# A change to a kernel

A Trainium2 kernel in Tile for eight cores. Each change is traced through the code before it is run; then its result is given, and at the end why.

## The inputs

From the reference program:

~~~python
D_MODEL = 1024
BATCH = 1
SEQ = 512
DEPTH = 2
CHUNK = 64
Q_BLOCK = 128
MEM_LEN = 256
BRANCH_D = D_MODEL // 2
N_BRANCH = 3
CONV_D = BRANCH_D
CONV_K = 31
DIFF_HEADS = 4
DIFF_DH = D_MODEL // 16
DIFF_VD = 2 * DIFF_DH
DIFF_D = DIFF_HEADS * DIFF_VD
GMLP_D = BRANCH_D
GMLP_GROUPS = 4
GMLP_GD = GMLP_D // GMLP_GROUPS
GMLP_CHUNK = 128
N_REL_BUCKETS = 32
REL_MAX_DIST = 128
XATTN_HEADS = 4
XATTN_DH = D_MODEL // 8
XATTN_D = XATTN_HEADS * XATTN_DH
D_FF = 2816
FFN_K = 3
EPS = 1e-6
NEG_INF = -1e30
COL_A = 2 * CONV_D
COL_QK = DIFF_HEADS * 2 * DIFF_DH
COL_V = DIFF_D
COL_C = 2 * GMLP_D
COL_G = N_BRANCH * D_MODEL
IN_COLS = COL_A + 2 * COL_QK + COL_V + COL_C + COL_G
SPLITS = (COL_A, COL_A + COL_QK, COL_A + 2 * COL_QK, COL_A + 2 * COL_QK + COL_V, COL_A + 2 * COL_QK + COL_V + COL_C)
kernel_name = 'hybrid_chunk_causal_encoder'
~~~

The reference program's inputs, by name, type and shape, before any split over the cores:

~~~text
x: bfloat16 [1, 512, 1024]
mem: bfloat16 [1, 256, 1024]
rel_bias: bfloat16 [32, 4]
norm_mix_g: bfloat16 [2, 1024]
w_in: bfloat16 [2, 1024, 6656]
gate_b: bfloat16 [2, 3, 1024]
conv_w: bfloat16 [2, 31, 512]
conv_b: bfloat16 [2, 512]
conv_ln_g: bfloat16 [2, 512]
conv_ln_b: bfloat16 [2, 512]
lam_q1: bfloat16 [2, 64]
lam_k1: bfloat16 [2, 64]
lam_q2: bfloat16 [2, 64]
lam_k2: bfloat16 [2, 64]
subln_g: bfloat16 [2, 128]
gmlp_ln_g: bfloat16 [2, 512]
gmlp_ln_b: bfloat16 [2, 512]
w_s: bfloat16 [2, 4, 128, 128]
b_s: bfloat16 [2, 4, 128]
w_br: bfloat16 [2, 3, 512, 1024]
w_out: bfloat16 [2, 1024, 1024]
norm_xattn_g: bfloat16 [2, 1024]
norm_mem_g: bfloat16 [2, 1024]
w_xq: bfloat16 [2, 1024, 512]
w_xkv: bfloat16 [2, 1024, 1024]
w_xo: bfloat16 [2, 512, 1024]
norm_ffn_g: bfloat16 [2, 1024]
w_up: bfloat16 [2, 1024, 5632]
ffn_conv_w: bfloat16 [2, 3, 5632]
ffn_conv_b: bfloat16 [2, 5632]
w_down: bfloat16 [2, 2816, 1024]
norm_final_g: bfloat16 [1024]
~~~

## The kernel

This version passes the check below. Parts that the changes do not touch are left out, as marked.

~~~python
import math
from contextlib import ExitStack
import numpy as np
import ml_dtypes
from concourse import mybir
import concourse.bass as bass
BF = mybir.dt.bfloat16
F32 = mybir.dt.float32
FH = mybir.dt.float16
AF = mybir.ActivationFunctionType
ALU = mybir.AluOpType
AX = mybir.AxisListType
G = [list(range(8))]
# ... lines 14 to 31 left out
def kernel(tc, ins, outs):
    nc = tc.nc
    bf = ml_dtypes.bfloat16
    pid = nc.partition_id()
# ... lines 36 to 42 left out
    oh_d = nc.inline_tensor(oh[0:32].astype(bf), name="c_b")
# ... lines 44 to 47 left out
    cm_d = nc.inline_tensor(cm.astype(bf), name="c_dyn")
    wvec_d = nc.dram_tensor("wvec_scratch", [1, 640], BF)
    dbg_n = [0]
    def dbg(name, ap):
        if DEBUG is None:
            return
        shape = list(ap.shape)
        t = nc.dram_tensor("dbg_" + name, shape, ap.dtype)
        DEBUG.append("dbg_" + name)
        nc.sync.dma_start(out=t[tuple(slice(None) for _ in shape)], in_=ap)
# ... lines 58 to 66 left out
    ):
        ld = nc.sync
        def mm_tile(shape=(128, 512)):
            return pm.tile(list(shape), F32, name="mm")
        def tr_tile(shape=(128, 512), dt=FH):
            return pt.tile(list(shape), dt, name="tr")
        def bcast_load(eng, tile_ap, src_ap, n):
            eng.dma_start(out=tile_ap, in_=src_ap.unsqueeze(0).to_broadcast([n] + list(src_ap.shape)))
        xb = cp.tile([128, 512], BF, name="xb")
# ... lines 76 to 79 left out
        warm = cp.tile([128, 1], F32, name="warm")
        nc.scalar.activation(out=warm[:], in_=mhalf[:, 0:1], func=AF.Exp)
        cA = cp.tile([128, 448], BF, name="cA")
        nc.sync.dma_start(out=cA[:], in_=cA_d[:, :])
        ident, flip, id2 = cA[:, 0:128], cA[:, 128:256], cA[:, 256:320]
        def gb_load(src, nm, eng):
            t = cp.tile([128, 2, 512], BF, name=nm)
# ... lines 87 to 97 stand in the diff
        def load_win_a(l):
            w = ins["w_in"][l]
            wqk = wp.tile([128, 8, 128], BF, name="wqk")
            ld.dma_start(out=wqk[:, :, 0:64], in_=kview(w[:, bass.ds(1024 + pid * 64, 64)]))
            ld.dma_start(out=wqk[:, :, 64:128], in_=kview(w[:, bass.ds(1536 + pid * 64, 64)]))
            W["wqk"] = wqk
        def load_wv(l):
            w = ins["w_in"][l]
# ... lines 106 to 119 left out
        def load_wc(l, which=(0, 1, 2, 3)):
            w = ins["w_in"][l]
            if which[0] == 0:
                wc_ = wp.tile([128, 8, 1024], BF, name="wc", tag="wc")
                W["wc"] = wc_
            for q in which:
                ld.dma_start(out=W["wc"][:, 2 * q:2 * q + 2, :], in_=kview(w[256 * q:256 * q + 256, 2560:3584]))
        def load_br(l, which=(2, 0, 1)):
            if which[0] == 2:
                wbr_ = wp.tile([128, 3, 4, 1024], BF, name="wbr", tag="wbr")
                W["br"] = wbr_
            wbr = W["br"]
            for i in which:
                for q in range(2):
                    ld.dma_start(out=wbr[:, i, 2 * q:2 * q + 2, :], in_=kview(ins["w_br"][l, i][256 * q:256 * q + 256, :]))
        def load_out(l):
            wout = wp.tile([128, 8, 1024], BF, name="wout")
# ... lines 137 to 139 left out
        def load_x(l):
            wxx = wp.tile([128, 8192], BF, name="wxx", tag="wc")
            wxq = wxx[:, 0:4096].rearrange("p (k f) -> p k f", k=8)
            wxo = wxx[:, 4096:8192].rearrange("p (k f) -> p k f", k=4)
# ... lines 144 to 160 left out
        def hold(ap):
            nc.sync.dma_start(out=scr[:], in_=ap)
        identh = cp.tile([128, 128], FH, name="identh")
# ... lines 164 to 172 left out
        ones = cp.tile([1, 128], BF, name="ones")
        nc.gpsimd.memset(ones[:], 1.0)
        def rstd_of(src, p, n, scale, eps):
            v = tp.tile([128, 4], F32, name="rv")
            nc.vector.tensor_scalar(out=v[:p, :n], in0=src, scalar1=scale, scalar2=eps, op0=ALU.mult, op1=ALU.add)
            r = tp.tile([128, 4], F32, name="rr")
            nc.gpsimd.tensor_tensor(out=r[:p, :n], in0=v[:p, :n], in1=mhalf[:p, :n], op=ALU.pow)
            return r
# ... lines 181 to 205 stand in the diff
                if q == 1 and mid is not None:
                    mid()
                trf = pt.tile([128, 256], F32, name="tr")
                for j in range(2):
                    nc.tensor.transpose(trf[:, 128 * j:128 * j + 128], h[:, 256 * q + 128 * j:256 * q + 128 * j + 128], identf[:])
                trs.append(trf)
            return trs
        def transp_and_rstd(h, ss):
# ... lines 214 to 229 stand in the diff
            for q in range(2):
                nc.vector.tensor_tensor(out=hs[:, 256 * q:256 * q + 256].rearrange("p (m t) -> p m t", m=4),
                                        in0=trf[q][:].rearrange("p (m t) -> p m t", m=4),
                                        in1=rbs[:].unsqueeze(1).to_broadcast([128, 4, 64]), op=ALU.mult)
            return hs
        def kt_of(m):
            return 4 * (m % 2) + m // 2
        def allgather(dst, src, pat="R p f -> S p R f"):
            with tc.collective(replica_groups=G, shared_outs=[dst], sems=1) as cc:
                inc = cc.remote_dma_broadcast_einops(dst, src, remote_sem=cc.sems[0], repeat=pat)
                cc.wait_inc(cc.sems[0], inc, acquire=[dst])
        def allgather_T(dst, src):
            sv = src[:].rearrange("p (m f) -> p m f", m=8)
            with tc.collective(replica_groups=G, shared_outs=[dst[:]], sems=2) as cc:
                incs = [cc.remote_dma_broadcast_einops(dst[:, 4 * q:4 * q + 4, :], sv[:, 4 * q:4 * q + 4, :], remote_sem=cc.sems[q],
                                                       repeat="R p m f -> S p m (R f)") for q in range(2)]
                for q in range(2):
                    cc.wait_inc(cc.sems[q], incs[q], acquire=[dst[:, 4 * q:4 * q + 4, :]])
        def alltoall(dst, src, pat="R p S f -> S p R f"):
            with tc.collective(replica_groups=G, shared_outs=[dst], sems=1) as cc:
                inc = cc.remote_dma_broadcast_einops(dst, src, remote_sem=cc.sems[0], rearrange=pat)
# ... lines 251 to 284 stand in the diff
            return t
        P_glg, P_glb = row_load("gmlp_ln_g", 128), row_load("gmlp_ln_b", 128)
        load_wg(0, (2,))
        wsl = ap_.tile([64, 8, 128], BF, name="wsl", tag="h2")
        nc.sync.dma_start(out=wsl[:], in_=ins["w_s"][:, :, bass.ds((pid % 2) * 64, 64), :].rearrange("l g t s -> t (l g) s"))
        bsl = cp.tile([1, 8, 64], BF, name="bsl")
        nc.sync.dma_start(out=bsl[:], in_=ins["b_s"][:, :, bass.ds((pid % 2) * 64, 64)].rearrange("l g t -> (l g) t").unsqueeze(0))
        lamt = ap_.tile([64, 4, 2, 64], BF, name="lamt", tag="hs3")
        for i, nm in enumerate(("lam_q1", "lam_q2", "lam_k1", "lam_k2")):
# ... lines 294 to 297 left out
        clr = cp.tile([16, 128], BF, name="clr")
        nc.sync.dma_start(out=clr[0:8, :], in_=ins["conv_ln_g"][:, :].rearrange("l (k p) -> (l k) p", p=128))
        nc.sync.dma_start(out=clr[8:16, :], in_=ins["conv_ln_b"][:, :].rearrange("l (k p) -> (l k) p", p=128))
        M = {}
        def load_mem():
            M["mgr"] = cp.tile([128, 2, 8], BF, name="mgr")
            nc.sync.dma_start(out=M["mgr"][:], in_=ins["norm_mem_g"][:, :].rearrange("l (p k) -> p l k", k=8))
            memr_ = ap_.tile([128, 2, 1024], BF, name="memr", tag="dR")
            M["memr"] = memr_[:]
            m0 = ap_.tile([128, 4096], BF, name="mem0", tag="kvR0")
            m1 = ap_.tile([128, 4096], BF, name="mem1", tag="kvR1")
            M["wkv"] = m0[:, 0:2048].rearrange("p (l k f) -> p l k f", l=2, k=8)
            M["T"] = m1[:, 0:2048].rearrange("p (k t) -> p k t", k=8)
            M["hi"] = [m[:, 2048:3072].rearrange("p (k f) -> p k f", k=8) for m in (m0, m1)]
            M["lo"] = [m[:, 3072:4096].rearrange("p (k f) -> p k f", k=8) for m in (m0, m1)]
            nc.sync.dma_start(out=M["memr"], in_=ins["mem"][0].rearrange("(a p) f -> p a f", p=128))
            for l in range(DEPTH):
                nc.sync.dma_start(out=M["wkv"][:, l, :, :], in_=ins["w_xkv"][l].rearrange("(p k) f -> p k f", k=8))
        mg = cp.tile([128, 16], F32, name="mg")
        mr = cp.tile([128, 2], F32, name="mr")
        def mem_T():
            memr = M["memr"]
            nc.vector.tensor_copy(out=mg[:], in_=M["mgr"][:].rearrange("p l k -> p (l k)"))
            mss = tp.tile([128, 2], F32, name="mss")
            mjunk = tp.tile([128, 1024], BF, name="mjunk", bufs=1, tag="mC")
# ... lines 323 to 325 left out
            for q in range(2):
                tr = pt.tile([128, 1024], BF, name="tr")
                for i in range(4):
                    for a in range(2):
                        nc.tensor.transpose(tr[:, 256 * i + 128 * a:256 * i + 128 * a + 128], memr[:, a, 4 * q + i::8], ident)
                nc.vector.tensor_copy(out=M["T"][:, 4 * q:4 * q + 4, :].rearrange("p k t -> p (k t)"), in_=tr[:])
            nc.vector.tensor_copy(out=mr[:], in_=mrr[:, 0:2])
        kvs = ap_.tile([128, 2, 512], FH, name="kvs")
        selt = cp.tile([128, 2], F32, name="selt")
        def mem_w(l):
            for k in range(8):
                nc.scalar.activation(out=M["hi"][l][:, k, :], in_=M["wkv"][:, l, k, :], func=AF.Copy, scale=mg[:, 8 * l + k:8 * l + k + 1])
                nc.vector.scalar_tensor_tensor(out=M["lo"][l][:, k, :], in0=M["wkv"][:, l, k, :], scalar=mg[:, 8 * l + k:8 * l + k + 1],
                                               in1=M["hi"][l][:, k, :], op0=ALU.mult, op1=ALU.subtract)
        def mem_kv_mm(l):
            pkv = mm_tile()
            for a in range(2):
                for hl, gw in enumerate((M["hi"][l], M["lo"][l])):
                    for k in range(8):
                        nc.tensor.matmul(pkv[:, 128 * a:128 * a + 128], lhsT=M["T"][:, k, 128 * a:128 * a + 128], rhs=gw[:, k, :],
                                         start=(hl + k == 0), stop=(hl + k == 8))
            tok = tp.tile([128, 256], F32, name="tok", tag="zT", bufs=1)
            for a in range(2):
                nc.vector.tensor_scalar(out=tok[:, 128 * a:128 * a + 128], in0=pkv[:, 128 * a:128 * a + 128], scalar1=mr[:, a:a + 1], scalar2=None, op0=ALU.mult)
            return tok
        def mem_kv_fin(l, tok):
            trk = pt.tile([128, 256], F32, name="tr")
# ... lines 353 to 360 left out
        def setup_wcol():
            tr = tr_tile(dt=BF)
# ... lines 363 to 371 left out
        def setup_gbias():
            tr = tr_tile(dt=BF)
# ... lines 374 to 377 left out
        def setup_ws():
            for l in range(DEPTH):
                tr = tr_tile(dt=BF)
# ... lines 381 to 386 left out
        def setup_lam():
            subg = cp.tile([128, 2], F32, name="subg")
            tr = tr_tile(dt=BF)
# ... lines 390 to 409 left out
        def setup_fc(fcr):
            fc = cp.tile([128, 6, 8], F32, name="fc")
            tr = tr_tile(dt=BF)
# ... lines 413 to 424 left out
        def gelu2(ps, out, shape):
# ... lines 426 to 431 left out
            th = tp.tile([128, 512], F32, name="gth", tag="fth")
# ... lines 433 to 435 left out
        for l in range(DEPTH):
# ... lines 437 to 442 left out
            cc = wcol_stack.enter_context(tc.collective(replica_groups=G, shared_outs=[cR[:], oR[:], gR[:]], sems=5))
            def exch(k, dst, src):
                inc = cc.remote_dma_broadcast_einops(dst, src, remote_sem=cc.sems[k], rearrange="R p S f -> S p R f")
                cc.wait_inc(cc.sems[k], inc, acquire=[dst])
# ... lines 447 to 455 left out
            def v_mm():
                v_ps = mm_tile()
                for m in range(8):
                    nc.tensor.matmul(v_ps[:], lhsT=hT[:, m, bass.ds((pid // 2) * 128, 128)], rhs=wc[:, kt_of(m), 512:1024], start=(m == 0), stop=(m == 7))
                return v_ps
            def v_gelu(v_ps):
                v2 = tp.tile([128, 512], F32, name="v2", bufs=1)
                gelu2(v_ps[:], v2[:], (128, 512))
                return v2
            def v_norm(v2):
                st = tp.tile([128, 6], F32, name="bst")
                nc.vector.bn_stats(out=st[:], in_=v2[:])
# ... lines 468 to 470 left out
                vh = tp.tile([128, 512], F32, name="vh", bufs=1)
                nc.vector.scalar_tensor_tensor(out=vh[:], in0=v2[:], scalar=mv[:, 0:1], in1=P_glg[:, l, :], op0=ALU.subtract, op1=ALU.mult)
                vn = tp.tile([128, 512], FH, name="vn", bufs=1)
                nc.vector.scalar_tensor_tensor(out=vn[:], in0=vh[:], scalar=r[:, 0:1], in1=P_glb[:, l, :], op0=ALU.mult, op1=ALU.add)
# ... lines 475 to 481 stand in the diff
            qT = ap_.tile([64, 512], FH, name="qT")
            kT = ap_.tile([64, 512], FH, name="kT")
            nc.scalar.activation(out=qT[:], in_=ps[0:64, :], func=AF.Identity, scale=0.125)
            nc.vector.tensor_copy(out=kT[:], in_=ps[64:128, :])
            ps = mm_tile()
            for m in range(8):
                nc.tensor.matmul(ps[:], lhsT=wa[:, kt_of(m), :], rhs=hT[:, m, :], start=(m == 0), stop=(m == 7))
# ... lines 489 to 502 left out
            def soft(i):
                n = 128 * (i + 1)
                s_ps = spss[i]
                nm = tp.tile([128, 1], F32, name="nmax")
                nc.vector.tensor_reduce(out=nm[:], in_=s_ps[:, 0:n], axis=AX.X, op=ALU.max, negate=True)
                pr = tp.tile([128, n], FH, name=f"prob{i}", bufs=1)
                nc.scalar.activation(out=pr[:], in_=s_ps[:, 0:n], func=AF.Exp, bias=nm[:], accum_out=sm[:, i:i + 1])
                prs[i] = pr
            def glu_part():
                nc.vector.scalar_tensor_tensor(out=glu[0:64, 30:542], in0=tb[:], scalar=1.0, in1=ps[0:64, :], op0=ALU.add, op1=ALU.mult)
                nc.vector.tensor_copy(out=glu[64:128, 29:541], in_=glu[0:64, 30:542])
            score(3)
            soft(3)
# ... lines 516 to 529 stand in the diff
                    nc.tensor.matmul(psv[:, 128 * t:128 * t + 128], lhsT=hT[:, m, 128 * t:128 * t + 128], rhs=wv[:, kt_of(m), :],
# ... lines 531 to 536 stand in the diff
                tr = tr_tile()
                for j in range(i + 1):
                    nc.tensor.transpose(tr[:, 128 * j:128 * j + 128], prs[i][:, 128 * j:128 * j + 128], identh[:])
                PTi = ap_.tile([128, i + 1, 128], FH, name=f"PT{i}")
                nc.vector.tensor_copy(out=PTi[:, 0:i + 1, :].rearrange("p a b -> p (a b)"), in_=tr[:, 0:n])
                PTs[i] = PTi
            c_ps = mm_tile()
# ... lines 544 to 555 left out
            o_ps = po.tile([128, 4, 128], F32, name="o_ps")
# ... lines 557 to 560 left out
            for hh in range(2):
                nc.vector.tensor_tensor(out=o_s[:, :, hh, :], in0=o_ps[64 * hh:64 * hh + 64, :, :],
                                        in1=ri[64 * hh:64 * hh + 64, :].unsqueeze(2).to_broadcast([64, 4, 128]), op=ALU.mult)
            exch(1, oR[:], o_s[:].rearrange("p i h v -> p (i h) v"))
            conv(3)
            c_s = ap_.tile([64, 4, 2, 64], FH, name="c_s")
            for hh in range(2):
# ... lines 568 to 576 stand in the diff
                subg, neglam = setup_lam()
                clc = cp.tile([128, 16], F32, name="clc")
                tr = tr_tile(dt=BF)
                nc.tensor.transpose(tr[:, 0:16], clr[:], ident[0:16, 0:16])
                nc.vector.tensor_copy(out=clc[:], in_=tr[:, 0:16])
            vn = v_norm(v2)
            gs = ap_.tile([128, 3, 8, 64], FH, name="gs")
            def gate(i):
                ps = mm_tile()
                for m in range(8):
                    nc.tensor.matmul(ps[:], lhsT=wg[:, i, kt_of(m), :], rhs=hT[:, m, :], start=(m == 0), stop=(m == 7))
                nc.scalar.activation(out=gs[:, i, :, :].rearrange("p s t -> p (s t)"), in_=ps[:], func=AF.Tanh, scale=0.5,
                                     bias=gbias[:, 3 * l + i:3 * l + i + 1])
                exch(2 + i, gR[:, i, :, :], gs[:, i, :, :])
            def sv_part():
                sv_ps = mm_tile()
                for g in range(4):
                    nc.tensor.matmul(sv_ps[:, 64 * g:64 * g + 64], lhsT=ones[:], rhs=bsl[:, 4 * l + g, :], start=True, stop=False)
                    nc.tensor.matmul(sv_ps[:, 64 * g:64 * g + 64], lhsT=vn[:, 128 * g:128 * g + 128], rhs=wsT[l][:, g, :], start=False, stop=True)
                ycT = ap_.tile([128, 4, 64], FH, name="ycT")
                nc.vector.tensor_tensor(out=ycT[:].rearrange("p a b -> p (a b)"), in0=sv_ps[:, 0:256], in1=u2[:], op=ALU.mult)
                dbg(f"yc{l}", ycT[:])
                return ycT
            gate(2)
            od = tp.tile([64, 4, 128], F32, name="od", bufs=1)
            o4 = oR[:].rearrange("p (h m) v -> p h m v", m=2)
            nc.vector.scalar_tensor_tensor(out=od[:], in0=o4[:, :, 1, :], scalar=neglam[:, l:l + 1], in1=o4[:, :, 0, :], op0=ALU.mult, op1=ALU.add)
            oss = tp.tile([64, 4], F32, name="oss")
# ... lines 605 to 612 stand in the diff
            mv = tp.tile([64, 2], F32, name="bmv2")
# ... lines 614 to 619 stand in the diff
            nc.vector.tensor_tensor(out=rdg[:], in0=identf[0:64, 0:64].unsqueeze(1).to_broadcast([64, 4, 64]),
# ... lines 621 to 628 stand in the diff
                G_x = gb_load(ins["norm_xattn_g"], "G_x", nc.sync)
                load_x(0)
                mem_T()
# ... lines 632 to 638 stand in the diff
                g_fin = cp.tile([128, 512], BF, name="g_fin")
                for h in range(2):
                    bcast_load(nc.sync, g_fin[64 * h:64 * h + 64, :], ins["norm_final_g"][512 * h:512 * h + 512], 64)
            wbr, wout = W["br"], W["out"]
            def br(i, yT):
                b_ps = mm_tile()
                for f in range(8):
                    for k in range(4):
                        nc.tensor.matmul(b_ps[:, 64 * f:64 * f + 64], lhsT=wbr[:, i, k, 128 * f:128 * f + 128], rhs=yT[:, k, :],
                                         start=(k == 0), stop=(k == 3))
                return b_ps
            def gmul(out, i, b_ps, q):
# ... lines 651 to 657 stand in the diff
            zT = tp.tile([128, 4, 64], F32, name="zT", bufs=1)
            thT = tp.tile([128, 4, 64], F32, name="thT", bufs=1)
            nc.vector.tensor_tensor(out=zT[:], in0=trz[:].rearrange("p (k t) -> p k t", k=4),
                                    in1=clc[:, 4 * l:4 * l + 4].unsqueeze(2).to_broadcast([128, 4, 64]), op=ALU.mult)
            nc.vector.tensor_tensor(out=zT[:], in0=zT[:], in1=clc[:, 8 + 4 * l:12 + 4 * l].unsqueeze(2).to_broadcast([128, 4, 64]), op=ALU.add)
            nc.scalar.activation(out=thT[:], in_=zT[:], func=AF.Tanh, scale=0.5)
# ... lines 664 to 693 stand in the diff
            allgather(kvR[:], kvs[:, l, :])
# ... lines 695 to 711 stand in the diff
                nc.scalar.copy(out=h2[:, 0, q], in_=trf[i][:])
                nc.vector.tensor_tensor(out=h2[:, 1, q], in0=trf[i][:], in1=h2[:, 0, q], op=ALU.subtract)
# ... lines 714 to 724 stand in the diff
            nc.vector.tensor_tensor(out=xq[:, 1].rearrange("p a b -> p (a b)"), in0=q_ps[:, 0:256], in1=xqh, op=ALU.subtract)
            nm = tp.tile([128, 2], F32, name="xnm")
# ... lines 727 to 733 stand in the diff
                s_ps = mm_tile()
                s_pss.append(s_ps)
                for t, (a, b) in enumerate(((0, 0), (0, 1), (1, 0))):
                    for hh in range(2):
                        nc.tensor.matmul(s_ps[64 * hh:64 * hh + 64, 0:256], lhsT=xq[:, a, 2 * j + hh, :],
                                         rhs=kvR[:, 2 * j + hh, 256 * b:256 * b + 256], start=(t == 0), stop=(t == 2))
# ... lines 740 to 756 stand in the diff
                j, hh = hd // 2, hd % 2
                for mt in range(2):
# ... lines 759 to 772 stand in the diff
                fc = setup_fc(fcr)
                hold(hF[0:1, 7, 0:8])
                load_out(1)
                load_wc(1)
            wup, wdn = W["ffn"]
            acts = []
            def conv_taps(ps, y, f, t0, t1, base):
# ... lines 780 to 782 left out
                for d in (1, 2):
                    lo = max(t0, d)
                    nc.vector.scalar_tensor_tensor(out=y[:p, lo:t1], in0=ps[:p, lo - d - base:t1 - d - base], scalar=f[:, 4 * l + 2 - d:4 * l + 3 - d],
                                                   in1=y[:p, lo:t1], op0=ALU.mult, op1=ALU.add)
            def silu(p, y, th):
                nc.vector.scalar_tensor_tensor(out=y[:p, :], in0=th[:p, :], scalar=1.0, in1=y[:p, :], op0=ALU.add, op1=ALU.mult)
            for j in range(3):
                p = 128 if j < 2 else 96
                a = ap_.tile([128, 512], FH, name=f"act{j}")
                ys = []
                for gq in range(2):
# ... lines 794 to 797 left out
                    for t0, t1, base in (((0, 256, 0), (256, 512, 254)) if last else ((0, 512, 0),)):
                        ps = mm_tile()
                        for m in range(8):
                            nc.tensor.matmul(ps[:p, 0:t1 - base], lhsT=wup[:, kt_of(m), c0:c0 + p], rhs=hF[:, m, base:t1], start=(m == 0), stop=(m == 7))
                        conv_taps(ps, y, f, t0, t1, base)
                        if last:
                            nc.vector.tensor_tensor(out=a[:p, t0:t1], in0=ys[0][:p, t0:t1], in1=y[:p, t0:t1], op=ALU.mult)
                    ys.append(y)
                    if gq == 0:
                        th = tp.tile([128, 512], F32, name="fth")
# ... lines 808 to 815 stand in the diff
            dR = ap_.tile([128, 8, 512], FH, name="dR")
            for S0 in (0, 4):
                pss = {}
                for js in ((0, 1), (2,)):
                    for S in range(S0, S0 + 4):
                        if js[0] == 0:
                            pd = mm_tile()
                            pss[S] = pd
                        ps = pss[S]
# ... lines 825 to 829 left out
                        if js[0] == 2:
                            if S % 2 == 0:
                                nc.vector.tensor_copy(out=ds_[:, S, :], in_=ps[:])
                            else:
                                nc.scalar.copy(out=ds_[:, S, :], in_=ps[:])
            with tc.collective(replica_groups=G, shared_outs=[dR[:]], sems=2) as cd:
                incs = [cd.remote_dma_broadcast_einops(dR[:, :, q], ds_[:, :, q], remote_sem=cd.sems[i], rearrange="R p S f -> S p R f")
                        for i, q in enumerate(HV)]
# ... lines 838 to 869 stand in the diff
~~~

## The check

Each version is built for the chip and then run in the instruction-level simulator with its race detector on. The run must end, and the outputs must be finite and agree with the reference within bounds. A version can fail by a data race, a semaphore race, a deadlock, NaN or inf, wrong values, a read of memory that it has not written, or a refusal by the build. The simulator fills memory that was never written with NaN and refuses most reads of bytes that still belong to an earlier tile. Tile gives a tile its slot at its first write; tiles of one tag take their slots in the order in which the code first writes them, while other ready work may be reordered; a deadlock over slots is found when the kernel is built. The race detector takes semaphore waits and drains, with what follows from them, as order. Queue order serves between TensorE's matmuls and transposes, except in the row-tile case below; on another engine it does not order a compute instruction's write after an earlier compute instruction's read, whatever the distance. It also counts as data races, when nothing orders them, two engines on one PSUM bank and 32-partition quadrant, reads included; two matmuls from different row tiles of one tiling mode into one bank and quadrant; and two Pool instructions in which different Q7 cores both read or both write the same 16 partitions, the cores being counted from each operand's start partition. A wait on an engine's compute instruction covers its earlier compute instructions. Most reads of SBUF or PSUM bytes last written under another tensor's name are refused, padding included.

## Change 1, to the kernel above

~~~diff
--- before.py
+++ after.py
@@ -87,11 +87,11 @@
             for h in range(2):
                 bcast_load(eng, t[64 * h:64 * h + 64, :, :], src[:, 512 * h:512 * h + 512], 64)
             return t
-        G_mix = gb_load(ins["norm_mix_g"], "G_mix", nc.scalar)
+        G_mix = gb_load(ins["norm_mix_g"], "G_mix", nc.sync)
         tab = cp.tile([32, 1], BF, name="tab")
-        nc.scalar.dma_start(out=tab[:], in_=ins["rel_bias"][:, :])
+        nc.sync.dma_start(out=tab[:], in_=ins["rel_bias"][:, :])
         onehot = ap_.tile([32, 640], BF, name="onehot", tag="gs")
-        nc.scalar.dma_start(out=onehot[:], in_=oh_d[:, :])
+        nc.sync.dma_start(out=onehot[:], in_=oh_d[:, :])
         W = {}
         def kview(ap):
             return ap.rearrange("(k p) f -> p k f", p=128)
@@ -181,25 +181,30 @@
         X = ap_.tile([128, 512], F32, name="X")
         nc.vector.tensor_copy(out=X[:], in_=xb[:])
         HV = (slice(0, 256), slice(256, 512))
-        def add_X(ps, c):
-            for q in HV:
-                nc.vector.scalar_tensor_tensor(out=X[:, q], in0=ps[:, q], scalar=c, in1=X[:, q], op0=ALU.mult, op1=ALU.add)
-        def square_sum():
+        def upd_gain(gt, upd=None):
             ss = tp.tile([128, 2], F32, name="ss")
+            h = tp.tile([128, 512], F32, name="hx", bufs=1)
             for i, q in enumerate(HV):
+                if upd is not None:
+                    upd(i, q)
                 junk = tp.tile([128, 256], FH, name="junk")
                 nc.scalar.activation(out=junk[:], in_=X[:, q], func=AF.Square, accum_out=ss[:, i:i + 1])
-            return ss
+                nc.vector.tensor_tensor(out=h[:, q], in0=X[:, q], in1=gt[:, q], op=ALU.mult)
+            return h, ss
+        def add_from(pss, c):
+            def upd(i, q):
+                nc.vector.scalar_tensor_tensor(out=X[:, q], in0=pss[i][:, 0:256], scalar=c, in1=X[:, q], op0=ALU.mult, op1=ALU.add)
+            return upd
+        def fill(n):
+            if n > 0:
+                ps = po.tile([128, 512], F32, name="fill_ps", tag="o_ps")
+                for _ in range(n):
+                    nc.tensor.matmul(ps[:], lhsT=ident, rhs=xb[:], start=True, stop=True)
         def sumsq_rows(ss):
             ps = mm_tile()
             for i in range(2):
                 nc.tensor.matmul(ps[:, 0:1], lhsT=cmbt[:], rhs=ss[:, i:i + 1], start=(i == 0), stop=(i == 1))
             return ps
-        def gained(gt):
-            h = tp.tile([128, 512], F32, name="hx", bufs=1)
-            for q in HV:
-                nc.vector.tensor_tensor(out=h[:, q], in0=X[:, q], in1=gt[:, q], op=ALU.mult)
-            return h
         def transp_f(h, mid=None):
             trs = []
             for q in range(2):
@@ -214,16 +219,19 @@
             res = []
             trf = transp_f(h, lambda: res.append(sumsq_rows(ss)))
             return trf, rstd_of(res[0][:, 0:1], 128, 1, 1.0 / 1024, EPS)
-        def keep_warm(rhs, n):
-            ps = po.tile([128, 512], F32, name="warm_ps", tag="o_ps")
-            for _ in range(n):
-                nc.tensor.matmul(ps[:], lhsT=identh[:], rhs=rhs, start=True, stop=True)
-        def norm_T(gt, nm):
-            ss = square_sum()
-            h = gained(gt)
+        def norm_T(gt, nm, upd=None, mid=None):
+            h, ss = upd_gain(gt, upd)
+            if upd is not None:
+                fill(2)
             trf, r = transp_and_rstd(h, ss)
+            if mid is not None:
+                mid()
+            else:
+                fill(2)
             rb = mm_tile()
             nc.tensor.matmul(rb[:, 0:64], lhsT=r[:, 0:1].to_broadcast([128, 128]), rhs=id2h[:], start=True, stop=True)
+            if mid is None:
+                fill(2)
             rbs = tp.tile([128, 64], F32, name="rbs")
             nc.scalar.copy(out=rbs[:], in_=rb[:, 0:64])
             hs = ap_.tile([128, 512], FH, name=nm)
@@ -251,34 +259,37 @@
                 cc.wait_inc(cc.sems[0], inc, acquire=[dst])
         load_win_a(0)
         load_wv(0)
-        Bt = cp.tile([128, 512], BF, name="Bt")
-        wv_ps = mm_tile()
-        wv_ps2 = mm_tile()
-        nc.tensor.matmul(wv_ps[0:1, :], lhsT=tab[:, 0:1], rhs=onehot[:, 0:512], start=True, stop=True)
-        nc.tensor.matmul(wv_ps2[0:1, 0:128], lhsT=tab[:, 0:1], rhs=onehot[:, 512:640], start=True, stop=True)
-        wvec = ap_.tile([1, 640], BF, name="wvec", tag="act2")
-        nc.vector.tensor_copy(out=wvec[:, 0:512], in_=wv_ps[0:1, :])
-        nc.vector.tensor_copy(out=wvec[:, 512:640], in_=wv_ps2[0:1, 0:128])
-        nc.sync.dma_start(out=wvec_d[:, :], in_=wvec[:])
-        hs = norm_T(G_mix[:, 0, :], "hs1")
-        nc.sync.dma_start(out=Bt[:], in_=bass.AP(wvec_d, 0, [[1, 128], [1, 512]]))
-        hT = ap_.tile([128, 8, 512], FH, name="hT1", tag="hT")
-        hold(hs[0:1, 0:8])
-        keep_warm(hs[:], 6)
-        allgather_T(hT, hs)
         dynt = cp.tile([128, 66], BF, name="dynt")
-        nc.sync.dma_start(out=dynt[:], in_=cm_d[bass.ds(pid, 1)].rearrange("o p c -> (o p) c"))
+        nc.gpsimd.dma_start(out=dynt[:], in_=cm_d[bass.ds(pid, 1)].rearrange("o p c -> (o p) c"))
+        cbt = cp.tile([1, 2, 64], BF, name="cbt")
+        nc.gpsimd.dma_start(out=cbt[:], in_=ins["conv_b"][:, :].unsqueeze(0))
+        gbr = cp.tile([6, 128], BF, name="gbr")
+        nc.gpsimd.dma_start(out=gbr[:], in_=ins["gate_b"][:, :, bass.ds(pid * 128, 128)].rearrange("l a b -> (l a) b"))
         wl = cp.tile([32, 128], BF, name="wl")
         nc.gpsimd.memset(wl[:], 0.0)
         for l in range(DEPTH):
             nc.sync.dma_start(out=wl[16 * l:16 * l + 15, :], in_=ins["conv_w"][l][0:30, :].rearrange("(a b) c -> a (b c)", b=2))
             nc.sync.dma_start(out=wl[16 * l + 15:16 * l + 16, 0:64], in_=ins["conv_w"][l][30:31, :])
+        load_wc(0, (0,))
+        Bt = cp.tile([128, 512], BF, name="Bt")
+        wvec = ap_.tile([1, 640], BF, name="wvec", tag="act2")
+        wv_pss = []
+        def bias_mm():
+            wv_ps, wv_ps2 = mm_tile(), mm_tile()
+            nc.tensor.matmul(wv_ps[0:1, :], lhsT=tab[:, 0:1], rhs=onehot[:, 0:512], start=True, stop=True)
+            nc.tensor.matmul(wv_ps2[0:1, 0:128], lhsT=tab[:, 0:1], rhs=onehot[:, 512:640], start=True, stop=True)
+            wv_pss.extend((wv_ps, wv_ps2))
+        hs = norm_T(G_mix[:, 0, :], "hs1", mid=bias_mm)
+        nc.scalar.copy(out=wvec[:, 0:512], in_=wv_pss[0][0:1, :])
+        nc.scalar.copy(out=wvec[:, 512:640], in_=wv_pss[1][0:1, 0:128])
+        nc.sync.dma_start(out=wvec_d[:, :], in_=wvec[:])
+        hT = ap_.tile([128, 8, 512], FH, name="hT1", tag="hT")
+        hold(hs[0:1, 0:8])
+        fill(9)
+        allgather_T(hT, hs)
+        nc.sync.dma_start(out=Bt[:], in_=bass.AP(wvec_d, 0, [[1, 128], [1, 512]]))
         nc.gpsimd.memset(Bt[64:128, 448:512], -1e30)
-        cbt = cp.tile([1, 2, 64], BF, name="cbt")
-        nc.sync.dma_start(out=cbt[:], in_=ins["conv_b"][:, :].unsqueeze(0))
-        gbr = cp.tile([6, 128], BF, name="gbr")
-        nc.sync.dma_start(out=gbr[:], in_=ins["gate_b"][:, :, bass.ds(pid * 128, 128)].rearrange("l a b -> (l a) b"))
-        load_wc(0)
+        load_wc(0, (1, 2, 3))
         def row_load(nm, p):
             t = cp.tile([p, 2, 512], BF, name=nm + "_t")
             bcast_load(nc.sync, t[:], ins[nm][:, :], p)
@@ -475,7 +486,7 @@
                 return vn
             if l > 0:
                 u2 = u_part()
-                keep_warm(hs[:], 3)
+                fill(3)
             ps = mm_tile()
             for m in range(8):
                 nc.tensor.matmul(ps[:], lhsT=wqk[:, kt_of(m), :], rhs=hT[:, m, :], start=(m == 0), stop=(m == 7))
@@ -516,14 +527,16 @@
             glu_part()
             score(2)
             soft(2)
-            v_ps = v_mm()
+            if l > 0:
+                v_ps = v_mm()
             score(1)
             soft(1)
             score(0)
             soft(0)
             ri = tp.tile([128, 4], F32, name="rinv")
             nc.vector.reciprocal(out=ri[:], in_=sm[:])
-            v2 = v_gelu(v_ps)
+            if l > 0:
+                v2 = v_gelu(v_ps)
             psv = mm_tile()
             for t in range(4):
                 for m in range(8):
@@ -531,6 +544,8 @@
                                      start=(m == 0), stop=(m == 7))
             V = ap_.tile([128, 4, 128], FH, name="V")
             nc.scalar.copy(out=V[:].rearrange("p a b -> p (a b)"), in_=psv[:])
+            if l == 0:
+                v_ps = v_mm()
             PTs = {}
             def ptr(i):
                 n = 128 * (i + 1)
@@ -568,9 +583,9 @@
                 nc.scalar.copy(out=c_s[:, :, hh, :], in_=c_ps[64 * hh:64 * hh + 64, 0:256].rearrange("p (b c) -> p b c", b=4))
             exch(0, cR[:], c_s[:].rearrange("p b h c -> p (b h) c"))
             if l == 0:
-                hold(c_s[0:1, 0, 0, 0:8])
                 load_mem()
-                load_br(0, (2,))
+                load_br(0, (2, 1))
+                v2 = v_gelu(v_ps)
                 u2 = u_part()
                 nc.vector.tensor_copy(out=selt[:], in_=dynt[:, 64:66])
                 setup_ws()
@@ -605,8 +620,6 @@
             ojk = tp.tile([64, 128], FH, name="ojk", bufs=1)
             for k in range(4):
                 nc.scalar.activation(out=ojk[:], in_=od[:, k, :], func=AF.Square, accum_out=oss[:, k:k + 1])
-            gate(0)
-            ycT = sv_part()
             cRf = cR[:].rearrange("p a b -> p (a b)")
             st = tp.tile([64, 6], F32, name="bst2")
             nc.vector.bn_stats(out=st[:], in_=cRf)
@@ -614,6 +627,8 @@
             nc.vector.bn_aggr(out=mv[:], in_=st[:])
             rc = rstd_of(mv[:, 1:2], 64, 1, 1.0, EPS)
             ro = rstd_of(oss[:], 64, 4, 1.0 / 128, EPS)
+            gate(0)
+            ycT = sv_part()
             za = tp.tile([64, 512], F32, name="za", bufs=1)
             nc.vector.tensor_scalar(out=za[:], in0=cRf, scalar1=mv[:, 0:1], scalar2=rc[:64, 0:1], op0=ALU.subtract, op1=ALU.mult)
             rdg = tp.tile([64, 4, 64], F32, name="rdg", bufs=1)
@@ -621,8 +636,6 @@
                                     in1=ro[:64, 0:4].unsqueeze(2).to_broadcast([64, 4, 64]), op=ALU.mult)
             gate(1)
             if l == 0:
-                hold(gs[0:1, 0, 0, 0:8])
-                load_br(0, (1,))
                 hold(gs[0:1, 1, 0, 0:8])
                 load_br(0, (0,))
                 load_out(0)
@@ -632,7 +645,6 @@
                 mem_w(0)
                 tok = mem_kv_mm(0)
                 make_diag(1)
-                mem_w(1)
                 mem_kv_fin(0, tok)
                 fcr = load_fc()
                 G_f = gb_load(ins["norm_ffn_g"], "G_f", nc.sync)
@@ -651,7 +663,6 @@
                 nc.vector.scalar_tensor_tensor(out=out[:, q], in0=gR[:, i, :, :].rearrange("p r t -> p (r t)")[:, q], scalar=1.0,
                                                in1=b_ps[:, q], op0=ALU.add, op1=ALU.mult)
             ALL = slice(0, 512)
-            bC = br(2, ycT)
             trz = pt.tile([128, 256], F32, name="tr")
             for k in range(4):
                 nc.tensor.transpose(trz[:, 64 * k:64 * k + 64], za[:, 128 * k:128 * k + 128], identf[0:64, 0:64])
@@ -664,30 +675,35 @@
             tr = pt.tile([128, 256], F32, name="tr")
             for k in range(4):
                 nc.tensor.matmul(tr[:, 64 * k:64 * k + 64], lhsT=od[:, k, :], rhs=rdg[:, k, :], start=True, stop=True)
+            bC = br(2, ycT)
             ybT = ap_.tile([128, 4, 64], FH, name="ybT")
             nc.scalar.activation(out=ybT[:].rearrange("p a b -> p (a b)"), in_=tr[:], func=AF.Identity, scale=subg[:, l:l + 1])
             yaT = ap_.tile([128, 4, 64], FH, name="yaT")
             nc.vector.scalar_tensor_tensor(out=yaT[:], in0=thT[:], scalar=1.0, in1=zT[:], op0=ALU.add, op1=ALU.mult)
             dbg(f"ya{l}", yaT[:])
             dbg(f"yb{l}", ybT[:])
-            mC = tp.tile([128, 512], F32, name="mC", bufs=1)
+            mC = tp.tile([128, 512], FH, name="mC", bufs=1)
             gmul(mC, 2, bC, ALL)
-            bB = br(1, ybT)
-            mB = tp.tile([128, 512], F32, name="mB", bufs=1, tag="v2")
-            gmul(mB, 1, bB, ALL)
-            nc.vector.tensor_tensor(out=mC[:], in0=mC[:], in1=mB[:], op=ALU.add)
-            bA = br(0, yaT)
-            mA = tp.tile([128, 512], F32, name="mA", bufs=1, tag="vh")
+            mA = tp.tile([128, 512], FH, name="mA", bufs=1, tag="vh")
+            mB = tp.tile([128, 512], FH, name="mB", bufs=1, tag="v2")
+            order = (1, 0) if l == 0 else (0, 1)
+            b1 = br(order[0], (yaT, ybT)[order[0]])
+            gmul(mA, order[0], b1, ALL)
+            nc.vector.tensor_tensor(out=mC[:], in0=mC[:], in1=mA[:], op=ALU.add)
+            b2 = br(order[1], (yaT, ybT)[order[1]])
             mT = ap_.tile([128, 8, 64], FH, name="mT")
             mTf = mT[:].rearrange("p a b -> p (a b)")
             for q in HV:
-                gmul(mA, 0, bA, q)
-                nc.vector.tensor_tensor(out=mTf[:, q], in0=mA[:, q], in1=mC[:, q], op=ALU.add)
-            w_ps = mm_tile()
-            for f in range(8):
-                for h in range(2):
-                    nc.tensor.matmul(w_ps[64 * h:64 * h + 64, :], lhsT=mT[:, f, :], rhs=wout[:, f, 512 * h:512 * h + 512],
-                                     start=(f == 0), stop=(f == 7))
+                gmul(mB, order[1], b2, q)
+                nc.vector.tensor_tensor(out=mTf[:, q], in0=mB[:, q], in1=mC[:, q], op=ALU.add)
+            fill(3)
+            w_pss = [mm_tile(), mm_tile()]
+            for f0 in (0, 4):
+                for q in range(2):
+                    for f in range(f0, f0 + 4):
+                        for h in range(2):
+                            nc.tensor.matmul(w_pss[q][64 * h:64 * h + 64, 0:256], lhsT=mT[:, f, :],
+                                             rhs=wout[:, f, 512 * h + 256 * q:512 * h + 256 * q + 256], start=(f == 0), stop=(f == 7))
             wcol_stack.close()
             dbg(f"gate{l}", gR[:].rearrange("p a r t -> p (a r) t"))
             kvR = ap_.tile([128, 8, 512], FH, name=f"kvR{l}")
@@ -695,17 +711,15 @@
             if l > 0:
                 hold(gR[0:1, 1, 0, 0:8])
                 load_x(l)
-            keep_warm(mTf, 3)
-            add_X(w_ps, 0.25)
-            dbg(f"xmix{l}", X[:])
             load_ffn(l)
             if l == 0:
                 load_win_a(1)
                 load_wv(1)
                 load_wg(1)
             wxq, wxo = W["x"]
-            h2f = gained(G_x[:, l, :])
-            ss = square_sum()
+            h2f, ss = upd_gain(G_x[:, l, :], add_from(w_pss, 0.25))
+            dbg(f"xmix{l}", X[:])
+            fill(3)
             trf, r = transp_and_rstd(h2f, ss)
             h2 = ap_.tile([128, 2, 512], FH, name="h2")
             for i, q in enumerate(HV):
@@ -714,11 +728,12 @@
             rs = tp.tile([128, 1], F32, name="xrs")
             nc.vector.tensor_scalar(out=rs[:], in0=r[:, 0:1], scalar1=128 ** -0.5, scalar2=None, op0=ALU.mult)
             q_ps = mm_tile()
-            for g in range(4):
-                for hl in range(2):
-                    for m in range(8):
+            for hl, mq in ((0, 0), (0, 4), (1, 0), (1, 4)):
+                for g in range(4):
+                    for m in range(mq, mq + 4):
                         nc.tensor.matmul(q_ps[:, 64 * g:64 * g + 64], lhsT=wxq[:, kt_of(m), 128 * g:128 * g + 128], rhs=h2[:, hl, 64 * m:64 * m + 64],
                                          start=(m + hl == 0), stop=(m + hl == 8))
+            fill(2)
             xq = ap_.tile([128, 2, 4, 64], FH, name="xq")
             xqh = xq[:, 0].rearrange("p a b -> p (a b)")
             nc.scalar.copy(out=xqh, in_=q_ps[:, 0:256])
@@ -727,7 +742,6 @@
             xp = tp.tile([128, 2, 256], FH, name="xp", bufs=1)
             sm = tp.tile([128, 2], F32, name="xsm")
             ri = tp.tile([128, 2], F32, name="xri")
-            tr = tr_tile()
             xPT = ap_.tile([128, 4, 128], FH, name="xPT")
             s_pss = []
             for j in range(2):
@@ -740,17 +754,21 @@
                 nc.vector.tensor_reduce(out=nm[:, j:j + 1], in_=s_ps[:, 0:256], axis=AX.X, op=ALU.max, negate=True)
                 nc.vector.tensor_scalar(out=nm[:, j:j + 1], in0=nm[:, j:j + 1], scalar1=rs[:], scalar2=None, op0=ALU.mult)
                 nc.scalar.activation(out=xp[:, j, :], in_=s_ps[:, 0:256], func=AF.Exp, scale=rs[:], bias=nm[:, j:j + 1], accum_out=sm[:, j:j + 1])
-            keep_warm(xq[:].rearrange("p a b c -> p (a b c)"), 4)
+            fill(5)
             for j in range(2):
                 nc.vector.reciprocal(out=ri[:, j:j + 1], in_=sm[:, j:j + 1])
                 nc.vector.tensor_scalar(out=xp[:, j, :], in0=xp[:, j, :], scalar1=ri[:, j:j + 1], scalar2=None, op0=ALU.mult)
+            xtrs = []
+            for j in range(2):
+                tr = tr_tile()
+                xtrs.append(tr)
                 for mt in range(2):
-                    o = (2 * j + mt) * 128
-                    nc.tensor.transpose(tr[:, o:o + 128], xp[:, j, 128 * mt:128 * mt + 128], identh[:])
+                    nc.tensor.transpose(tr[:, 128 * mt:128 * mt + 128], xp[:, j, 128 * mt:128 * mt + 128], identh[:])
                 if j == 0:
-                    nc.vector.tensor_copy(out=xPT[:, 0:2, :].rearrange("p a b -> p (a b)"), in_=tr[:, 0:256])
+                    nc.scalar.copy(out=xPT[:, 0:2, :].rearrange("p a b -> p (a b)"), in_=tr[:, 0:256])
                 else:
-                    nc.scalar.copy(out=xPT[:, 2:4, :].rearrange("p a b -> p (a b)"), in_=tr[:, 256:512])
+                    nc.vector.tensor_copy(out=xPT[:, 2:4, :].rearrange("p a b -> p (a b)"), in_=tr[:, 0:256])
+                fill(1)
             xo_ps = mm_tile()
             xoT = ap_.tile([128, 4, 64], FH, name="xoT")
             for hd in range(4):
@@ -759,14 +777,20 @@
                     nc.tensor.matmul(xo_ps[:, 64 * hd:64 * hd + 64], lhsT=kvR[:, 4 + hd, 128 * mt:128 * mt + 128],
                                      rhs=xPT[:, 2 * j + mt, 64 * hh:64 * hh + 64], start=(mt == 0), stop=(mt == 1))
             nc.scalar.copy(out=xoT[:].rearrange("p a b -> p (a b)"), in_=xo_ps[:, 0:256])
-            ps = mm_tile()
-            for k in range(4):
-                for h in range(2):
-                    nc.tensor.matmul(ps[64 * h:64 * h + 64, :], lhsT=xoT[:, k, :], rhs=wxo[:, k, 512 * h:512 * h + 512], start=(k == 0), stop=(k == 3))
-            add_X(ps, 1.0)
+            fill(2)
+            x_pss = [mm_tile(), mm_tile()]
+            for q in range(2):
+                for k in range(4):
+                    for h in range(2):
+                        nc.tensor.matmul(x_pss[q][64 * h:64 * h + 64, 0:256], lhsT=xoT[:, k, :],
+                                         rhs=wxo[:, k, 512 * h + 256 * q:512 * h + 256 * q + 256], start=(k == 0), stop=(k == 3))
+            h3 = norm_T(G_f[:, l, :], "hs3", add_from(x_pss, 1.0))
             dbg(f"xatt{l}", X[:])
-            h3 = norm_T(G_f[:, l, :], "hs3")
-            keep_warm(h3[:], 6)
+            if l == 0:
+                mem_w(1)
+                tok = mem_kv_mm(1)
+            else:
+                fill(12)
             hF = ap_.tile([128, 8, 512], FH, name="hT2", tag="hT")
             allgather_T(hF, h3)
             if l == 0:
@@ -808,8 +832,10 @@
                         nc.scalar.activation(out=th[:p, :], in_=y[:p, :], func=AF.Tanh, scale=0.5)
                         if j == 2:
                             silu(p, y, th)
+                        else:
+                            nc.gpsimd.tensor_scalar(out=th[:p, :], in0=th[:p, :], scalar1=1.0, scalar2=None, op0=ALU.add)
+                            nc.gpsimd.tensor_tensor(out=y[:p, :], in0=th[:p, :], in1=y[:p, :], op=ALU.mult)
                 if j < 2:
-                    silu(p, ys[0], th)
                     nc.gpsimd.tensor_tensor(out=a[:p, :], in0=ys[0][:p, :], in1=ys[1][:p, :], op=ALU.mult)
                 acts.append((a, p))
             ds_ = ap_.tile([128, 8, 512], FH, name="ds_", tag="hT")
@@ -838,32 +864,37 @@
                 for i, q in enumerate(HV):
                     cd.wait_inc(cd.sems[i], incs[i], acquire=[dR[:, :, q]])
             if l == 0:
-                tok = mem_kv_mm(1)
                 mem_kv_fin(1, tok)
-            else:
-                keep_warm(ds_[:, 7, :], 10)
+            fill(10)
             if l == 0:
                 hold(dR[0:1, 7, 0:8])
                 load_br(1, (2,))
-            for q in HV:
+            def upd_ffn(i, q):
                 ps = mm_tile()
                 for R in range(8):
                     nc.tensor.matmul(ps[:, 0:256], lhsT=identh[:], rhs=dR[:, R, q], start=(R == 0), stop=(R == 7))
                 nc.vector.scalar_tensor_tensor(out=X[:, q], in0=ps[:, 0:256], scalar=0.5, in1=X[:, q], op0=ALU.mult, op1=ALU.add)
-            dbg(f"xffn{l}", X[:])
             if l + 1 < DEPTH:
-                hs = norm_T(G_mix[:, l + 1, :], "hs1")
+                hs = norm_T(G_mix[:, l + 1, :], "hs1", upd_ffn)
+                dbg(f"xffn{l}", X[:])
                 hT = ap_.tile([128, 8, 512], FH, name="hT1", tag="hT")
                 allgather_T(hT, hs)
                 hold(hT[0:1, 7, 0:8])
                 load_br(1, (0, 1))
-        ss = square_sum()
+        h, ss = upd_gain(g_fin, upd_ffn)
+        dbg("xffn1", X[:])
         ps_r = sumsq_rows(ss)
         r = rstd_of(ps_r[:, 0:1], 128, 1, 1.0 / 1024, EPS)
         hfin = tp.tile([128, 512], BF, name="hfin", bufs=1)
-        nc.vector.scalar_tensor_tensor(out=hfin[:], in0=X[:], scalar=r[:, 0:1], in1=g_fin[:], op0=ALU.mult, op1=ALU.mult)
+        nc.vector.tensor_scalar(out=hfin[:, 0:256], in0=h[:, 0:256], scalar1=r[:, 0:1], scalar2=None, op0=ALU.mult)
+        nc.scalar.activation(out=hfin[:, 256:512], in_=h[:, 256:512], func=AF.Copy, scale=r[:, 0:1])
         fin = ap_.tile([128, 8, 512], BF, name="hT2", tag="hT")
-        allgather(fin[:], hfin[:])
+        with tc.collective(replica_groups=G, shared_outs=[fin[:]], sems=2) as cf:
+            incs = [cf.remote_dma_broadcast_einops(fin[:, :, q], hfin[:, q], remote_sem=cf.sems[i], repeat="R p f -> S p R f")
+                    for i, q in enumerate(HV)]
+            for i, q in enumerate(HV):
+                cf.wait_inc(cf.sems[i], incs[i], acquire=[fin[:, :, q]])
         ov = outs[0][0].rearrange("(R r) (h f) -> h r R f", R=8, h=2)
-        for h in range(2):
-            (nc.sync if h == 0 else nc.scalar).dma_start(out=ov[h], in_=fin[64 * h:64 * h + 64, :, :])
+        for q in HV:
+            for h in range(2):
+                (nc.sync if h == 0 else nc.scalar).dma_start(out=ov[h][:, :, q], in_=fin[64 * h:64 * h + 64, :, q])
~~~

### Trace

1. Hunks in order.
- Loads of `G_mix`, `tab`, `onehot` move from `nc.scalar` to `nc.sync`.
- `add_X`, `square_sum` and `gained` merge into `upd_gain`; `keep_warm` becomes `fill`, still on tag `o_ps`.
- `norm_T` gains `upd` and `mid`; the bias matmuls go into `mid`.
- `dynt`, `cbt`, `gbr` load through gpsimd; `load_wc(0)` splits into (0,) and (1,2,3).
- For l==0, `v_mm` and `v_gelu` move later.
- `load_br(0, (2, 1))` absorbs a load; `gate(0)` and `sv_part` move; `mem_w(1)` and `mem_kv_mm(1)` move to after `norm_T(G_f)`.
- `mA`, `mB`, `mC` become FH; branch order varies by l; `w_ps` splits into two banks.
- The `q_ps` loop is reordered; xattn transposes use two tiles; `x_pss` splits into two banks.
- silu for j<2 goes to gpsimd; the final normalisation and allgather are split by half.

2. Does each `fill` have legal operands and a slot? `nc.tensor.matmul(ps[:], lhsT=ident, rhs=xb[:], start=True, stop=True)` reads two bf16 SBUF tiles loaded early and writes 128 x 512 fp32, which is one 2 KiB bank. Nothing reads the result. It shares the tag of `o_ps`, as `keep_warm` did, and its only accessors are TensorE writes. The slot frees by itself.

3. `upd_gain`: for i=0, q=0:256, then i=1, q=256:512. Each trip updates X, squares X into `ss[:, i:i+1]`, and writes `h[:, q]`. Both `ss` columns and both halves of `h` are written before the transposes. `add_from` reads `pss[i][:, 0:256]`, and the new `w_pss` and `x_pss` write exactly columns 0:256 of both partition halves. Width and name match.

4. `bias_mm` makes two mm tiles between the sum-of-squares tile and `rb`. Could slots run out? `wv_pss` is emptied by scalar copies written after `norm_T`. The pool depth is in a left-out line. The earlier code also held `wv_ps` and `wv_ps2` at the same time. With three slots, `rb` takes the sum-of-squares slot, whose reader already precedes `r`. Nothing printed shows a shortage.

5. `load_wc(0, (0,))` allocates, since `which[0] == 0`; `(1, 2, 3)` skips allocation and fills `2*q` = 2, 4, 6. All eight k planes are written once. `load_br(0, (2, 1))` allocates with 2, and `(0,)` follows, so planes 2, 1, 0 are all written before `br`.

6. `mem_w(1)` moved: does it read bytes whose slot has been taken? `M["wkv"] = m0[:, 0:2048]` sits in `mem0`, tag `kvR0`, and `mem_w(1)` reads `M["wkv"][:, 1, k, :]` from it. The layer-0 `kvR` named `kvR0` is first written by `allgather(kvR[:], kvs[:, l, :])`, now ahead of `mem_w(1)` in the code. With one slot, that first write waits for the release of `mem0`, hence for `mem_w(1)`. `mem_w(1)` itself needs only `wkv`, `mg`, and writes in `m1` (tag `kvR1`, already allocated). It does not depend on X or kvR. It is ready work that can be scheduled earlier, so a cycle is not forced by data; it would be one only if the scheduler kept the ACT or DVE order of the text. This remains possible, not shown, since the `ap_` depth is left out.

7. `mem_kv_mm(1)` then makes `tok` under tag `zT`, read by `mem_kv_fin(1, tok)` before layer 1's `zT`. The layer-0 `zT` is finished by then. `M["T"]` and the layer-1 hi/lo are in `m1`, whose tag is next taken by `kvR1` in layer 1. No problem there.

8. Split `w_pss`: order f0=0: q=0, f=0..3, both h; q=1, f=0..3; then f0=4. Two groups per tile are open together at h=0 and h=1, but they lie on partitions 0:64 and 64:128, different quadrants. The two q values lie in different tiles, hence different banks. No `start` clears another open group's bits. The accumulation survives.

9. `q_ps` reorder. One tile `q_ps = mm_tile()`, one bank, all 128 partitions, four groups at columns 64*g. The new nest is `for hl, mq in ((0, 0), (0, 4), (1, 0), (1, 4))`, then g, then m, with `start=(m + hl == 0)`. First trip, hl=0, mq=0:
- g=0: m=0 starts, m=1..3 add; columns 0:64 hold four terms.
- g=1: m=0 starts. The Trainium skill's PSUM page states that a first matmul clears the written-bits of the whole 2 KiB bank on the quadrants it writes, leaving data. Columns 0:64 lose their bits.
- g=2 clears those of g=0 and 1; g=3 clears those of g=0, 1, 2.

10. Second trip, hl=0, mq=4: g=0, m=4 has start False and its bits are clear, so it overwrites columns 0:64 instead of adding; m=5..7 then add. g=1 and g=2 do the same. g=3 still has its bits and adds. Trips (1,0) and (1,4) have m+hl at least 1, so no further start; all add. Final: g=0..2 hold 12 of 16 terms, missing hi m=0..3, while g=3 holds all 16. Three of four heads lose the leading part of half of the features.

11. Was this present before? The old order was g outermost, then hl and m, so each group closed before the next start. Does anything later repair it? `nc.scalar.copy(out=xqh, in_=q_ps[:, 0:256])` and the subtract read the damaged columns directly. The scores use them, with both layers affected. Values stay finite.

12. Transposes: each of two `tr` tiles gets columns 0:256 and is read at 0:256 into `xPT` 0:2 and 2:4. Covered. The gpsimd silu reads and writes SBUF on partitions from 0, and Tile orders the dependences; both operands are legal. The final halves of `hfin` are written by DVE and ACT and then broadcast as separate columns, with a semaphore each.

13. Weighing: the certain fault is the `q_ps` accumulation, met on every schedule in both layers once the kernel builds. No wait or race rule objects, and no unwritten bytes are read. The hi/lo split of `h2` and `xq` suggests that the scores are meant to be precise, so dropping half of the main sum for three heads should exceed the bounds. A build deadlock over tag `kvR0` is the lesser possibility. The forecast is finite but wrong outputs.

Verdict before the run: it gives wrong values (chance of passing: 5 in 100).

### Result

The version deadlocked.

~~~text
concourse.bass_interp.DeadlockException: Deadlock detected!
Tile kvR0_960 (needed by I-961, InstRemoteDMABroadcastHostgenTriggerAnt from kernel.py::246) is waiting for a slot of tag 'kvR0' (without tag= or offset=, a tile's tag is its name) of pool 'act' (bufs=1); all of that tag's slots are held by mem0_495.
If the tiles on a line above must be live at the same time, raise bufs= for their tag or give some of them another tag.
Core 0, ins I-962, InstRegisterAlu from kernel.py::246 deadlocked waiting for instruction I-961, InstRemoteDMABroadcastHostgenTriggerAnt from kernel.py::246 to start in instruction I-962
Core 0, ins I-963, InstRemoteDMABroadcastHostgenTriggerAnt from kernel.py::247 deadlocked waiting for instruction I-961, InstRemoteDMABroadcastHostgenTriggerAnt from kernel.py::246 to complete in instruction I-963
Core 0, ins I-963, InstRemoteDMABroadcastHostgenTriggerAnt from kernel.py::247 deadlocked waiting for instruction I-962, InstRegisterAlu from kernel.py::246 to start in instruction I-963
Core 0, ins I-964, InstRemoteWaitInc from kernel.py::248 deadlocked waiting for instruction I-963, InstRemoteDMABroadcastHostgenTriggerAnt from kernel.py::247 to complete in instruction I-964
Core 0, ins I-964, InstRemoteWaitInc from kernel.py::248 deadlocked waiting for instruction I-961, InstRemoteDMABroadcastHostgenTriggerAnt from kernel.py::246 to start in instruction I-964
Core 0, ins I-1010, InstTensorTensor from kernel.py::179 deadlocked waiting for instruction I-964, InstRemoteWaitInc from kernel.py::248 to start in instruction I-1010
Core 0, ins I-1017, InstTensorScalarPtr from kernel.py::729 deadlocked waiting for instruction I-1010, InstTensorTensor from kernel.py::179 to complete in instruction I-1017
Core 0, ins I-1088, InstTensorTensor from kernel.py::740 deadlocked waiting for instruction I-1017, InstTensorScalarPtr from kernel.py::729 to start in instruction I-1088
[cut]
~~~

## Trying a fix

The message says that kvR0_960, needed by I-961 at line 246, waits for the only slot of tag 'kvR0', held by mem0_495. Step 6 saw this pair but took the later reader for free work. The change put mem_w(1), which reads M["wkv"] in mem0, after that allgather. I-1010, the Pool pow of rstd_of (line 179), waits for I-964; I-1017, the rs product (line 729), waits for I-1010; I-1088, the xq subtraction (line 740), waits for I-1017 to start. The message is cut there; mem_w(1)'s VectorE readers come later in the text, likely in that queue. The repair must place them before the allgather; the old place adds no space, and mem_kv_mm(1) can stay late. Steps 9 and 10 hold too: q_ps needs one start for its bank.

~~~diff
--- before.py
+++ after.py
@@ -646,4 +646,5 @@
                 tok = mem_kv_mm(0)
                 make_diag(1)
+                mem_w(1)
                 mem_kv_fin(0, tok)
                 fcr = load_fc()
@@ -733,5 +734,5 @@
                     for m in range(mq, mq + 4):
                         nc.tensor.matmul(q_ps[:, 64 * g:64 * g + 64], lhsT=wxq[:, kt_of(m), 128 * g:128 * g + 128], rhs=h2[:, hl, 64 * m:64 * m + 64],
-                                         start=(m + hl == 0), stop=(m + hl == 8))
+                                         start=(g + m + hl == 0), stop=(g + m + hl == 11))
             fill(2)
             xq = ap_.tile([128, 2, 4, 64], FH, name="xq")
@@ -788,5 +789,4 @@
             dbg(f"xatt{l}", X[:])
             if l == 0:
-                mem_w(1)
                 tok = mem_kv_mm(1)
             else:
~~~

Every reader of mem0 now precedes the kvR0 allgather, so the slot frees without any later work, while mem1 keeps T and the layer-1 products for the late matmuls. In q_ps the single start clears the bank once; each other group's first matmul overwrites, and all 16 terms add. The remaining risks are a slot shortage after I-961 or a race anywhere that the deadlock hid, and the FH rounding of mA, mB and mC. None is visible in the printed lines, so passing is more likely. Chance of passing: 77 in 100.

The patched version passed the check.

The run confirms that the two repairs, the return of `mem_w(1)` and the single `start`, pass together; neither was run alone, nor the patched version on a chip. For the check, the patch cures the fault and gives up only the late place of `mem_w(1)`. "The repair must place them before the allgather" is too strong: layer 1's weights outside `mem0` would also do. "q_ps needs one start" is too: closing each group before the next also serves. "likely in that queue" guesses at order not printed.

## Why change 1 failed

The rule comes from the message: tag `kvR0` of pool `act` has `bufs=1`, and a slot frees only after every access to its tile. Before the change, `mem_w(1)` stood before `mem_kv_fin(0, tok)`, ahead of the allgather, which protected it. The `pow` reads nothing of `kvR`, so order holds it and not data. The second rule is that of step 9: no `start` may fall in a bank and 32-partition quadrant while another group there has begun and still has terms to add.

On a chip. The build stops while the instructions are being ordered, so no program exists and nothing reaches a chip.

The trace in hindsight. Step 6 found the pair, then played it down: "It is ready work that can be scheduled earlier, so a cycle is not forced by data". It assumed that permission to reorder meant the scheduler would lift `mem_w(1)` over earlier Vector and Scalar work. It did not follow the order in the code from `allgather` through `rstd_of`, which runs `pow` on Pool, to the `tensor_scalar` on `rs`. Separate tags for `mem0` and `mem1`, each shared with one later `kvR`, suggested one slot each, though the printed code does not give the depth.

Step 13 therefore ranked the wrong fault first, as a build deadlock comes before any value.

Steps 9 and 10 hold by the Trainium skill's PSUM page. That fault was real in the code, but the build stopped before it could run.

To carry over. When a move puts a read of a tile after the first write of the next tile in the same tag, check whether that read is written behind work that waits, by data or by its engine's order, for the new tile's write. Do not count on the scheduler to lift it ahead because its own data are ready.
